# A change to a kernel

A Trainium2 kernel in Tile. Each change is traced through the code before it is run; then its result is given, and at the end why.

## The inputs

From the reference program:

~~~python
D_MODEL = 1024
BATCH = 1
SEQ = 1024
DEPTH = 1
ATT_HEADS = 16
ATT_HEAD_DIM = 64
KV_LATENT = 128
IDX_HEADS = 8
IDX_DIM = 64
TOPK_MAX = 256
Q_BLOCK = 128
REL_BUCKETS = 32
REL_MAX_DIST = 128
SSM_INNER = 2 * D_MODEL
SSM_HEAD_DIM = 64
SSM_HEADS = SSM_INNER // SSM_HEAD_DIM
SSM_GROUPS = 4
SSM_HEADS_PER_GROUP = SSM_HEADS // SSM_GROUPS
SSM_STATE = 128
SSM_CONV = 4
SSM_CHUNK = 128
SSM_XBC = SSM_INNER + 2 * SSM_GROUPS * SSM_STATE
FFN_DIM = 2816
FFN_CONV = 3
EPS = 1e-6
IN_SPLITS = (
    ATT_HEADS * ATT_HEAD_DIM,
    KV_LATENT,
    IDX_HEADS * IDX_DIM,
    IDX_DIM,
    IDX_HEADS,
    SSM_INNER,
    SSM_XBC,
    SSM_HEADS,
    D_MODEL,
    D_MODEL,
)
IN_COLS = sum(IN_SPLITS)
MEM_TOKENS = 256
ROPE_THETA = 10000.0
RMS_EPS = 1e-6
NEG_INF = -1e30
MLA_HEADS = 8
Q_LORA = 256
KV_LORA = 128
MLA_NOPE = 64
MLA_ROPE = 32
MLA_QK = MLA_NOPE + MLA_ROPE
MLA_V = 64
MLA_W = MLA_HEADS * MLA_V
DIFF_HEADS = 4
DIFF_D = 32
DIFF_V = 2 * DIFF_D
MEM_HEADS = 4
def setup_inputs(seed=0):
    out = dict(first_inputs(seed))
    for name, value in second_inputs(seed + 1).items():
        if name != "x":
            out[name + "_2"] = value
    return out
def setup_inputs(seed=0):
    import zlib
    import numpy as np
    out = dict(_drawn_inputs(seed))
    spreads = {}
    factors = {'kv_norm': 5.002,
     'conv_ssm_b': 6.474,
     'conv_ffn_b': 7.479,
     'norm_g_2': 8.0,
     'mla_q_norm_g_2': 8.0,
     'mla_kv_norm_g_2': 8.0,
     'mla_qn_g_2': 8.0,
     'mla_kn_g_2': 8.0,
     'diff_qn_g_2': 8.0,
     'diff_kn_g_2': 8.0,
     'diff_lambda_2': 3.97,
     'diff_subln_g_2': 8.0,
     'mem_norm_g_2': 8.0,
     'mem_qn_g_2': 8.0,
     'mem_kn_g_2': 8.0}
    for name, (base, spread) in spreads.items():
        noise = np.random.default_rng([zlib.crc32(name.encode()), seed]).standard_normal(out[name].shape)
        drawn = base * np.exp(spread * noise) if base else spread * noise
        out[name] = __import__('jax').numpy.asarray(drawn.astype(out[name].dtype))
    for name, factor in factors.items():
        out[name] = (out[name] * factor).astype(out[name].dtype)
    return out
~~~

## The kernel

This version passes the check below. Parts that the changes do not touch are left out, as marked.

~~~python
# ... lines 1 to 4 stand in the diff
import concourse.tile as tile
from concourse import mybir
F32 = mybir.dt.float32
F32R = mybir.dt.float32r
BF16 = mybir.dt.bfloat16
F16 = mybir.dt.float16
I32 = mybir.dt.int32
AF = mybir.ActivationFunctionType
ALU = mybir.AluOpType
AX = mybir.AxisListType
PSUM = bass.MemoryType.PSUM
DRAM = bass.MemoryType.DRAM
S = 1024
NB = 8
NEG = -1e30
TOPK = 256
EPS = 1e-6
# ... lines 22 to 51 left out
def layout(a):
# ... lines 53 to 58 left out
    q, cr, qi, ki, wi, z, xbc, dt, ga, gs = [w[:, o[i]:o[i + 1]] for i in range(10)]
# ... lines 60 to 106 left out
class Build:
    def __init__(self, nc, tc, I, out, dbg=None, stop=None):
        self.nc, self.tc, self.I, self.out = nc, tc, I, out
        self.dbg = dbg or (lambda *a: None)
        self.stop = stop
    def slab(self, name, dt=F32, shape=(128, 1024)):
        return self.sp.tile(list(shape), dt, name=name, tag="slab")
    def t4(self, name, dt=F32, shape=(128, 1024)):
        return self.tp.tile(list(shape), dt, name=name, tag="t4")
    def t2(self, name, dt=F32, shape=(128, 512)):
        return self.tp.tile(list(shape), dt, name=name, tag="t2")
    def sm(self, name, n, dt=F32):
        return self.mp.tile([128, n], dt, name=name, tag=f"m{n}", bufs=2 if n >= 128 else 8)
    def acc(self, name="acc"):
        return self.pa.tile([128, 1024], F32, name=name, tag="acc")
    def b1(self, name="b1"):
        return self.pb.tile([128, 512], F32, name=name, tag="b1")
    def tt(self, o, a, b, op):
        return self.nc.vector.tensor_tensor(o, a, b, op)
    def ts(self, o, a, s1, op0, s2=None, op1=None):
        if op1 is None:
            return self.nc.vector.tensor_scalar(o, a, s1, None, op0)
        return self.nc.vector.tensor_scalar(o, a, s1, s2, op0, op1)
    def stt(self, o, a, s, b, op0, op1):
        return self.nc.vector.scalar_tensor_tensor(out=o, in0=a, scalar=s, in1=b, op0=op0, op1=op1)
    def act(self, o, a, fn, **k):
        return self.nc.scalar.activation(o, a, fn, **k)
# ... lines 134 to 136 left out
    def load_w(self, src, n=1024):
        with self.tc.high_priority():
            raw = self.wp.tile([128, 1024], F32, name="wraw", tag="wraw")
            self.nc.sync.dma_start(raw[:, :n], src)
            hi = self.wp.tile([128, 1024], F32R, name="whi", tag="whi")
# ... lines 142 to 144 left out
    def mm(self, out, l, r, start, stop):
        self.nc.tensor.matmul(out, l, r, start=start, stop=stop)
    def dense(self, src, xs, order=None):
# ... lines 148 to 150 left out
        acc = self.acc("acc")
# ... lines 152 to 163 left out
        for _ in range(3):
# ... lines 165 to 167 left out
    def stats(self, tiles, gains=None):
        out = [self.b1("st") for _ in range(2)]
        ssum, n = None, len(tiles)
        for k, t in enumerate(tiles):
            sq = self.t4("sq")
            self.act(sq, t, AF.Square, **({} if gains is None else dict(scale=gains[:, k:k + 1])))
            if ssum is None:
                ssum = sq
            elif k < n - 1:
                self.tt(ssum, ssum, sq, ALU.add)
        for b in range(NB):
            bs = slice(b * 128, b * 128 + 128)
            for i, x in enumerate((ssum, sq)):
                self.mm(out[b // 4][:, (b % 4) * 128:(b % 4) * 128 + 128], x[:, bs], self.ones, i == 0, i == 1)
        return out
    def mean(self, v, st, cnt, add=EPS):
        for i, ps in enumerate(st):
            self.ts(v[:, 4 * i:4 * i + 4], ps.rearrange("p (b x) -> p b x", x=128)[:, :, 0], 1.0 / cnt, ALU.mult, add, ALU.add)
# ... lines 186 to 197 left out
    def scale_rows(self, dst, src, g, rb):
        for i, ps in enumerate(rb):
            self.stt(dst[:, i * 512:i * 512 + 512], src[:, i * 512:i * 512 + 512], g, ps, ALU.mult, ALU.mult)
    def norm_T(self, tiles, cnt=1024.0):
        v, r = self.sm("ms", 8), self.sm("rinv", 8)
        self.mean(v, self.stats(tiles), cnt)
        self.rsqrt(r, v, 8)
        return self.row_bcast(r)
    def run(self):
        nc, tc, I = self.nc, self.tc, self.I
        with tc.tile_pool(name="const", bufs=1) as self.cp, \
                tc.tile_pool(name="wts", bufs=2) as self.wp, \
                tc.tile_pool(name="slabs", bufs=self.NSLAB) as self.sp, \
                tc.tile_pool(name="t4p", bufs=5) as self.tp4, \
                tc.tile_pool(name="t2p", bufs=6) as self.tp2, \
# ... lines 213 to 219 stand in the diff
            if att is None:
                return
            with tc.tile_pool(name="ph2", bufs=1) as self.cp:
                self.consts2()
                with tc.tile_pool(name="ph1b", bufs=2) as self.fp:
                    self.ffn(att)
                if self.stop:
# ... lines 227 to 233 stand in the diff
        return self.tp4.tile(list(shape), dt, name=name, tag="t4")
    def t2(self, name, dt=F32, shape=(128, 512)):
        return self.tp2.tile(list(shape), dt, name=name, tag="t2")
    def cload(self, name, src, shape, dt=F32):
        t = self.cp.tile(list(shape), dt, name=name)
        self.nc.sync.dma_start(t, src)
        return t
    def load_consts(self):
        I, nc = self.I, self.nc
        with self.tc.high_priority():
            cm = self.cload("cm", I["c_mats"], (128, 7, 128))
        self.ident, self.ones, self.tri = cm[:, 0, :], cm[:, 1, :], cm[:, 2, :]
        self.sel127, self.cdiag, self.bones, self.flip = cm[:, 3, :], cm[:, 4, :], cm[:, 5, :], cm[:, 6, :]
        nm = self.cload("norms", I["norms"], (128, 56))
        self.g_mix, self.g_ffn, self.g_fin, self.g_2, self.g_mem, self.g_ssm = (
            nm[:, 0:8], nm[:, 8:16], nm[:, 16:24], nm[:, 24:32], nm[:, 32:40], nm[:, 40:56])
# ... lines 250 to 254 left out
    def block1(self):
        nc, tc, I = self.nc, self.tc, self.I
# ... lines 257 to 270 left out
        rb = self.norm_T(xt)
# ... lines 272 to 304 left out
        ps = self.acc("ctp")
# ... lines 306 to 313 left out
        self.gD = {k: self.dp.tile([8, 128, 1024], F32, name=k + "D") for k in ("w_ga", "w_gs")}
# ... lines 315 to 323 left out
        sc = {}
# ... lines 325 to 383 left out
    def ffn(self, att):
        nc, I = self.nc, self.I
# ... lines 386 to 391 left out
        for t in range(8):
            a = self.dense(I["w_ao"][t], ah)
            th, ms = self.t4("gal"), self.t4("msl")
# ... lines 395 to 412 left out
        rb = self.norm_T(x1)
# ... lines 414 to 445 left out
        self.x2 = x1
# ... lines 447 to 456 left out
        r0 = (h % 2) * 64
# ... lines 458 to 461 left out
        P = self.cp
# ... lines 463 to 469 left out
        self.act(e, e, AF.Exp, scale=-1.0)
# ... lines 471 to 484 left out
        ps = self.b1("acm")
# ... lines 486 to 507 left out
        at = self.t2("at")
# ... lines 509 to 523 left out
    def ssm_group(self, g, hs):
        nc, I = self.nc, self.I
        X = []
# ... lines 527 to 532 left out
        for c in range(NB):
            cs = slice(c * 128, c * 128 + 128)
            hd = slice(g * 8, g * 8 + 8)
            r0 = c * 32 + g * 8
            sg = self.t4("sg")
            s3 = sg.rearrange("p (h l) -> p h l", h=8)
# ... lines 539 to 588 left out
            for j in range(4):
                src = yd if w is None else w
                self.stt(X[j][:, cs], X[j][:, cs], self.dsk2[:, 4 * g + j:4 * g + j + 1],
                         src[:, j * 128:j * 128 + 128], ALU.mult, ALU.add)
        sq = []
# ... lines 594 to 600 left out
        rb = self.norm_T(X, cnt=512.0)
# ... lines 602 to 606 left out
    def topk(self, sc):
# ... lines 608 to 611 left out
        def T(n, dt=F32):
            return M.tile([128, 6], dt, name=n)
        cnt, s, nt, n255 = T("tk_cnt"), T("tk_s"), T("tk_n"), T("tk_n255")
        cand, tr, ok = T("tk_c", I32), T("tk_t", I32), T("tk_ok", I32)
        jk = self.t2("tk_j", BF16, (128, 1024))
        def count(i, b, scalar, op):
            nc.vector.tensor_scalar(jk[:, :nn[b]], sc[b][:, :nn[b]], scalar, 0.0, op, ALU.add,
                                    accum_out=cnt[:, i:i + 1])
# ... lines 620 to 647 left out
        for i, b in enumerate(bs):
            n = nn[b]
            eq = self.t2("tk_eq", BF16, (128, 1024))
            pre = self.t2("tk_pre", F16, (128, 1024))
# ... lines 652 to 660 left out
    def near_bias(self):
        nc, I = self.nc, self.I
# ... lines 663 to 666 left out
        ps = self.b1("rbp")
# ... lines 668 to 674 left out
        for i in range(4):
# ... lines 676 to 679 left out
            for e in range(2):
                ps = self.b1("nearp")
                self.mm(ps, self.flip, rv[:, e * 512:e * 512 + 512], True, True)
                nc.scalar.copy(t[:, e * 512:e * 512 + 512], ps)
# ... lines 684 to 686 left out
    def merge(*lists):
        out, pos, done = [], [0] * len(lists), [0.0] * len(lists)
        total = [sum(c for c, _ in l) or 1.0 for l in lists]
        while True:
            left = [i for i, l in enumerate(lists) if pos[i] < len(l)]
            if not left:
                return out
            i = min(left, key=lambda i: done[i] / total[i])
            out.append(lists[i][pos[i]])
# ... lines 696 to 703 stand in the diff
    def steps(self, l):
        for _, f in l:
            f()
    def attention1(self, cTD, nearD, mk):
        nc, I = self.nc, self.I
        ct = self.t4("ctl")
# ... lines 710 to 713 left out
        sums = [None] * 8
        st = {}
        def values(hq):
            wvh, wvl = self.load_w(I["wuv"][:, hq * 256:hq * 256 + 256], 256)
            vs = []
# ... lines 719 to 728 left out
        def head(h):
            if h % 4 == 0:
                st["v"] = values(h // 4)
            if h % 2 == 0:
                st["w"] = self.load_w(I["wuk"][:, h * 128:h * 128 + 256], 256)
                sums[h // 2] = self.sm("sums1", 16)
            wkh, wkl = st["w"]
            q = self.stack_q(self.qD, h)
            ps = self.acc("kps")
            for i, (w, c) in enumerate(((wkh, cT[0]), (wkh, cT[1]), (wkl, cT[0]))):
                for t in range(2):
                    self.mm(ps[:, t * 512:t * 512 + 512], w[:, (h % 2) * 128:(h % 2) * 128 + 128],
                            c[:, t * 512:t * 512 + 512], i == 0, i == 2)
            K = (self.slab("kkh", F32R), self.slab("kkl", F32R))
            self.split(ps, *K)
            near = self.t4("near1", F32, (128, 256))
            nc.sync.dma_start(near, nearD[h])
            return q, K, near, st["v"]
        def score(h, g, Ps, b):
            if b == 0:
                st[h] = head(h)
            q, K, near, vs = st[h]
            s3 = sums[h // 2].rearrange("p (b e) -> p b e", e=2)
            n = 128 * (b + 1)
            nfar = max(0, n - 256)
            nr = near
            if b >= 2:
                nr = self.t4("nearm", F32, (128, 256))
                nc.gpsimd.tensor_tensor(nr, near, mk[b][:, nfar:n], ALU.add)
            ps = self.scores([(q, K[0]), (q, K[1])], b, n)
            P = self.slab("P1")
            nm = self.sm("nm", 2)
            if nfar:
                nc.vector.tensor_tensor_reduce(
                    out=P[:, :nfar], in0=ps[:, :nfar], in1=mk[b][:, :nfar], scale=-1.0,
                    scalar=-NEG, op0=ALU.add, op1=ALU.min, accum_out=nm[:, 0:1])
            nc.vector.tensor_tensor_reduce(
                out=P[:, nfar:n], in0=ps[:, nfar:n], in1=nr[:, 256 - (n - nfar):], scale=-1.0,
                scalar=nm[:, 0:1] if nfar else -NEG, op0=ALU.add, op1=ALU.min,
                accum_out=nm[:, 1:2])
            self.act(P[:, :n], P[:, :n], AF.Exp, scale=-1.0, bias=nm[:, 1:2], accum_out=s3[:, b, h % 2:h % 2 + 1])
            Ps.append(P)
        def finish(h, g, o):
            t = h // 2
            if h % 2 == 0 and g == 0:
                att[t] = self.slab("att")
            self.fold(att[t][:, g * 512:g * 512 + 512], o, h % 2)
            if h % 2 == 1 and g == 1:
                self.div_rows(att[t], sums[t])
                self.dbg(f"att{t}", att[t])
        def unit(h, g):
            Ps = []
# ... lines 781 to 787 stand in the diff
        if r is None:
            r = self.sm("rsums", 16)
            nc.vector.reciprocal(r, sums)
        R = self.t4("Rb")
        nc.scalar.copy(R.rearrange("p (a d) -> p a d", d=64), r.unsqueeze(2).to_broadcast([128, 16, 64]))
        for hf in range(2):
            rb = self.b1("Rt")
            for b in range(4):
                nc.tensor.transpose(rb[:, b * 128:b * 128 + 128], R[:, (4 * hf + b) * 128:(4 * hf + b) * 128 + 128], self.ident)
            self.tt(A[:, hf * 512:hf * 512 + 512], A[:, hf * 512:hf * 512 + 512], rb, ALU.mult)
    def consts2(self):
        nc, I = self.nc, self.I
# ... lines 800 to 813 left out
        pf = self.cp.tile([128, 8], F32, name="posf")
# ... lines 815 to 828 left out
        self.cos = self.cp.tile([128, 8, 16], F32, name="cosT")
        self.act(self.sin, r, AF.Sin)
        self.act(k, r, AF.Abs)
        self.ts(k, k, -1.0, ALU.mult, math.pi / 2, ALU.add)
        self.act(self.cos, k, AF.Sin)
        lv = self.t2("lamv", F32, (128, 4, 32))
        nc.sync.dma_start(lv, bcast(I["lam_v"], 128, [[32, 4], [1, 32]]))
        l4 = lv.rearrange("p (a b) d -> p a b d", b=2)
        pr = self.t2("lamp", F32, (128, 2, 32))
        self.tt(pr, l4[:, :, 0, :], l4[:, :, 1, :], ALU.mult)
        ls = self.sm("lams", 2)
        nc.vector.tensor_reduce(ls, pr, AX.X, ALU.add)
        self.act(ls, ls, AF.Exp)
        self.nlam = self.cp.tile([128, 1], F32, name="nlam")
        self.tt(self.nlam, ls[:, 1:2], ls[:, 0:1], ALU.subtract)
# ... lines 844 to 852 stand in the diff
        nc = self.nc
        sq = self.t4("hsq")
        q3 = sq[:, :nh * d].rearrange("p (h d) -> p h d", h=nh)
        self.act(q3, x3, AF.Square)
        v, r = self.sm("hv", nh), self.sm("hr", nh)
        nc.vector.tensor_reduce(v, q3, AX.X, ALU.add)
        self.ts(v, v, 1.0 / d, ALU.mult, EPS, ALU.add)
        self.rsqrt(r, v, nh)
        if scale != 1.0:
            self.ts(r, r, scale, ALU.mult)
        self.tt(x3, x3, r.unsqueeze(2).to_broadcast([128, nh, d]), ALU.mult)
        self.tt(x3, x3, g.unsqueeze(1).to_broadcast([128, nh, d]), ALU.mult)
    def rope(self, x4, b0, nb, nh, out=None):
        out = x4 if out is None else out
        cs = self.cos[:, b0:b0 + nb, :].unsqueeze(2).to_broadcast([128, nb, nh, 16])
# ... lines 868 to 872 left out
        x1, x2 = x4[..., 0:16], x4[..., 16:32]
# ... lines 874 to 879 left out
    def proj_tok(self, hs, srcs):
# ... lines 881 to 892 left out
        outs = []
# ... lines 894 to 899 left out
    def softmax(self, ps, n, mask, sm, P=None):
        nc = self.nc
        P = self.slab("P2") if P is None else P
        nm = self.sm("nm2", 1)
        if mask:
            nc.vector.tensor_tensor_reduce(out=P[:, :n], in0=ps[:, :n], in1=self.cmask[:, 1024 - n:],
                                           scale=-1.0, scalar=-NEG, op0=ALU.add, op1=ALU.min, accum_out=nm)
            self.act(P[:, :n], P[:, :n], AF.Exp, scale=-1.0, bias=nm, accum_out=sm)
        else:
            nc.vector.tensor_reduce(nm, ps[:, :n], AX.X, ALU.max, negate=True)
            self.act(P[:, :n], ps[:, :n], AF.Exp, bias=nm, accum_out=sm)
        return P
    def scores(self, passes, b, n):
        ps = self.acc("s2")
        m = max(n, 256)
        for i, (q, k) in enumerate(passes):
            for t in range(0, m, 512):
                w = max(min(512, m - t), 256)
                self.mm(ps[:, t:t + w], q[:, b * 128:b * 128 + 128], k[:, t:t + w], i == 0, i == len(passes) - 1)
        return ps
    def pv_steps(self, Ps, g, mult, fin, evac, causal=True, nkb=None):
        nkb = 4 * g + 4 if causal else nkb
        st = {}
        def step(j):
            if j == 0:
                st["o"] = self.b1("pv")
            o = st["o"]
            first = max(0, j - 4 * g) if causal else 0
            pt = self.b1("pt2")
            for i in range(first, 4):
                self.nc.tensor.transpose(pt[:, i * 128:i * 128 + 128], Ps[i][:, j * 128:j * 128 + 128], self.ident)
            c = slice(first * 128, 512)
            mult(o, j, evac(j, pt, c, first == 3), c, j == 0, j == nkb - 1)
            if j == nkb - 1:
                fin(o)
        return [(4.0 - (max(0, j - 4 * g) if causal else 0), lambda j=j: step(j)) for j in range(nkb)]
    def pv_split(self, Ps, g, vst, fin):
        def evac(j, pt, c, narrow):
            if narrow:
                pf = self.t2("pf")
                self.nc.scalar.copy(pf[:, c], pt[:, c])
                return [pf]
            p = self.t2("ph2", F32R), self.t2("pl2", F32R)
            self.split(pt[:, c], p[0][:, c], p[1][:, c])
            return p
        def mult(o, j, ps, c, first, last):
            v = vst(j)
            if len(ps) == 1:
                v = v.bitcast(F32)
# ... lines 949 to 966 stand in the diff
        self.nc.scalar.copy(t[r], o[q])
        self.tt(dst[r], o[r], t[r], ALU.add)
    def vsplit(self, dst, src):
        self.split(src, dst[..., 0, :], dst[..., 1, :])
    def project2(self):
        nc, I = self.nc, self.I
        x2 = self.x2
        hs = []
        for k in range(8):
            hi, lo = self.slab("h3h", F32R), self.slab("h3l", F32R)
            self.act(hi, x2[k], AF.Copy, scale=self.gg[:, k:k + 1])
            self.stt(lo, x2[k], self.gg[:, k:k + 1], hi.bitcast(F32), ALU.mult, ALU.subtract)
# ... lines 979 to 994 stand in the diff
        self.ts(v2, v2, EPS, ALU.add)
        self.rsqrt(r2, v2, 8)
        self.tt(r2, r1, r2, ALU.mult)
        self.r1, self.r2 = r1, r2
        self.xfD = self.dp.tile([8, 128, 1024], F32, name="xfD")
        for k in range(8):
            nc.sync.dma_start(self.xfD[k], x2[k])
        self.wkv = self.fp.tile([128, 2, 2, 512], F32R, name="wkv")
        self.zD = self.dp.tile([8, 128, 1024], F32, name="zD")
        self.yD = self.dp.tile([8, 128, 1024], F32, name="yD")
        self.qkD = self.dp.tile([8, 2, 96, 2, 1024], F32, name="qkD")
        self.vD = self.dp.tile([2, 128, 8, 4, 64], F32, name="vD")
        self.dD = self.dp.tile([2, 2, 2, 128, 1024], F32, name="dD")
        self.mD = self.dp.tile([2, 2, 128, 1024], F32, name="mD")
# ... lines 1009 to 1011 left out
        for i, ps in enumerate(self.row_bcast(r2)):
# ... lines 1013 to 1028 left out
        prev = []
        for pr, no in self.mla_heads(0) + self.mla_heads(1):
            r = pr()
            prev.append((no, r))
            if len(prev) == 2:
                if fill:
                    fill.pop(0)()
                f, r = prev.pop(0)
# ... lines 1037 to 1040 left out
        f, r = prev.pop(0)
        f(r)
        for s in mq:
            self.headnorm(s.rearrange("p (h d) -> p h d", d=64), 16, 64, self.g_eq, 0.125)
        self.mem_kv()
        dv = self.proj_tok(hs, I["w_p2"][4])
        self.spill_T(mq, [self.mD[i] for i in range(2)])
# ... lines 1048 to 1055 stand in the diff
        ys = [None] * 8
        order = (6, 7, 4, 5, 0, 1, 2, 3)
        for t in order:
            y = self.t4("yl")
            nc.sync.dma_start(y, self.yD[t])
# ... lines 1061 to 1063 left out
        for t in range(8):
            x = self.slab("xo")
            nc.sync.dma_start(x, self.xfD[t])
            self.stt(x, x, self.g_fin[:, t:t + 1], rb1, ALU.mult, ALU.mult)
            self.dbg(f"xf{t}", x)
# ... lines 1069 to 1071 left out
    def spill_T(self, x, dst):
        for i in range(2):
            tp = self.acc("spT")
            for b in range(NB):
                nc_in = x[b // 4][:, (b % 4) * 256 + i * 128:(b % 4) * 256 + i * 128 + 128]
                self.nc.tensor.transpose(tp[:, b * 128:b * 128 + 128], nc_in, self.ident)
            hl = self.t4("spTh", F32R), self.t4("spTl", F32R)
# ... lines 1079 to 1091 stand in the diff
            m = self.t2("memt")
            nc.sync.dma_start(m[:, :256], I["memT"][k * 128:k * 128 + 128, :])
            self.act(m[:, :256], m[:, :256], AF.Square)
            if k == 0:
                ssum = m
            else:
                self.tt(ssum[:, :256], ssum[:, :256], m[:, :256], ALU.add)
        ps = self.b1("mst")
        for b in range(2):
            self.mm(ps[:, b:b + 1], ssum[:, b * 128:b * 128 + 128], self.ones[:, 0:1], b == 0, b == 1)
        v, r = self.sm("mv_", 2), self.sm("mr_", 2)
        self.ts(v, ps[:, 0:2], 1.0 / 1024, ALU.mult, EPS, ALU.add)
        self.rsqrt(r, v, 2)
        ms = [(self.slab("mh", F32R, (128, 4, 256)), self.slab("ml", F32R, (128, 4, 256))) for _ in range(2)]
# ... lines 1106 to 1125 left out
        self.mvs = self.slab("mvs", F32, (128, 2, 4, 64))
        nc.vector.tensor_copy(self.mvs.rearrange("p b h d -> p b (h d)"), kv[:, :, 256:512])
        kn = self.t2("mkn")
        nc.vector.tensor_copy(kn.rearrange("p (b c) -> p b c", b=2), kv[:, :, 0:256])
        self.headnorm(kn.rearrange("p (h d) -> p h d", d=64), 8, 64, self.g_ek, 1.0)
        self.mkT = self.slab("mkTa", F32R, (128, 2, 512)), self.slab("mkTb", F32R, (128, 2, 512))
        kb4 = kn.rearrange("p (b h o d) -> p b h o d", b=2, h=4, o=1)
        for h in range(4):
            K2 = self.t2("mk2", F32R, (128, 2, 2, 2, 64))
            src = kb4[:, :, h].to_broadcast([128, 2, 2, 64])
            nc.scalar.copy(K2[:, 0], src)
            self.tt(K2[:, 1], src, K2[:, 0].bitcast(F32), ALU.subtract)
            tp = self.pb.tile([128, 512], F32R, name="mkt", tag="b1")
            for a in range(2):
                for b in range(2):
                    nc.tensor.transpose(tp[:, (a * 2 + b) * 128:(a * 2 + b) * 128 + 128],
                                        K2[:, a, b].rearrange("p o d -> p (o d)"), self.ident_r)
# ... lines 1143 to 1224 stand in the diff
            ps = self.b1("dss")
            for b in range(NB):
                self.mm(ps[:, 2 * b:2 * b + 2], sq[:, b * 128:b * 128 + 128], self.bones[:, 0:128:64], b == 0, b == 7)
            self.ts(v, ps[:, 0:16], 1.0 / 64, ALU.mult)
            self.tt(v, v, r0, ALU.mult)
            self.tt(v, v, r0, ALU.mult)
# ... lines 1231 to 1244 stand in the diff
        sq = self.t4("cks")
        v, r = self.sm("ckv", 8), self.sm("ckr", 8)
        s3 = sq.rearrange("p (b d) -> p b d", b=8)
        for s in range(2):
            self.act(s3[:, 4 * s:4 * s + 4], kv_[s][:, :, 0:128], AF.Square)
        nc.vector.tensor_reduce(v, s3, AX.X, ALU.add)
        self.ts(v, v, 1.0 / 128, ALU.mult, EPS, ALU.add)
        self.rsqrt(r, v, 8)
        for s in range(2):
            self.tt(kv_[s][:, :, 0:128], kv_[s][:, :, 0:128],
                    r[:, 4 * s:4 * s + 4].unsqueeze(2).to_broadcast([128, 4, 128]), ALU.mult)
        tp = self.acc("ckt")
        for b in range(NB):
            nc.tensor.transpose(tp[:, b * 128:b * 128 + 128], kv_[b // 4][:, b % 4, 0:128], self.ident)
        kT = (self.slab("ckh", F32R), self.slab("ckl", F32R))
        self.act(kT[0], tp, AF.Copy, scale=self.kvn2)
# ... lines 1261 to 1270 left out
        sq = self.t4("cqs")
# ... lines 1272 to 1280 left out
        qT = []
# ... lines 1282 to 1291 left out
    def mla_heads(self, half):
        nc, I = self.nc, self.I
        qT, kT, kr, krs = self.lat
        ws = {}
        def products(bb):
# ... lines 1297 to 1307 left out
            K = self.slab("mlk", F32, (128, 2, 384))
            vs = self.t2("mlv", F32, (128, 2, 4, 64))
            for e in range(2):
# ... lines 1311 to 1322 left out
                p3 = pk.rearrange("p (h d) -> p h d", h=4)
# ... lines 1324 to 1327 left out
        def norms(bb, q, K):
# ... lines 1329 to 1334 left out
            sq = self.t2("ksq", F32, (128, 8, 64))
# ... lines 1336 to 1338 left out
            v2 = v.rearrange("p (b h) -> p b h", b=2)
# ... lines 1340 to 1342 left out
            self.tt(k3[:, :, 0:64], k3[:, :, 0:64], r.unsqueeze(2).to_broadcast([128, 8, 64]), ALU.mult)
            self.tt(k3[:, :, 0:64], k3[:, :, 0:64], self.g_mk[:, 0:64].unsqueeze(1).to_broadcast([128, 8, 64]), ALU.mult)
            self.tt(k4[..., 64:96], kr[:, 2 * bb:2 * bb + 2].unsqueeze(2).to_broadcast([128, 2, 4, 32]),
                    r.rearrange("p (b h) -> p b h", b=2).unsqueeze(3).to_broadcast([128, 2, 4, 32]), ALU.mult)
            for h in range(4):
                tp = self.b1("mlt")
                for i, x in enumerate((q4, k4)):
                    for e in range(2):
                        nc.tensor.transpose(tp[:96, (2 * i + e) * 128:(2 * i + e) * 128 + 128], x[:, e, h, :], self.ident)
                hl = self.t2("mlth", F32R), self.t2("mltl", F32R)
                self.split(tp[:96], hl[0][:96], hl[1][:96])
                for i in range(2):
                    nc.sync.dma_start(self.qkD[half * 4 + h, i, :, :, bb * 256:bb * 256 + 256],
                                      hl[i][:96].rearrange("p (a c) -> p a c", a=2).bitcast(F32))
# ... lines 1357 to 1401 stand in the diff
def kernel(**inputs):
    from concourse.bass_utils import run_bass_kernel_spmd
    a = {k: np.asarray(v) for k, v in inputs.items()}
    f = layout(a)
    nc = bacc.Bacc("TRN2", target_bir_lowering=False, num_devices=1)
    I = {k: nc.dram_tensor(k, v.shape, mybir.dt.from_np(v.dtype), kind="ExternalInput").ap() for k, v in f.items()}
# ... lines 1408 to 1410 left out
    return np.ascontiguousarray(r.results[0]["outT"].T)[None]
~~~

## The check

Each version is built for the chip and then run in the instruction-level simulator with its race detector on. The run must end, and the outputs must be finite and agree with the reference within bounds. A version can fail by a data race, a semaphore race, a deadlock, NaN or inf, wrong values, a read of memory that it has not written, or a refusal by the build. The simulator fills memory that was never written with NaN and refuses most reads of bytes that still belong to an earlier tile. Tile gives a tile its slot at its first write; tiles of one tag take their slots in the order in which the code first writes them, while other ready work may be reordered; a deadlock over slots is found when the kernel is built. The race detector takes semaphore waits and drains, with what follows from them, as order. Queue order serves between TensorE's matmuls and transposes, except in the row-tile case below; on another engine it does not order a compute instruction's write after an earlier compute instruction's read, whatever the distance. It also counts as data races, when nothing orders them, two engines on one PSUM bank and 32-partition quadrant, reads included; two matmuls from different row tiles of one tiling mode into one bank and quadrant; and two Pool instructions in which different Q7 cores both read or both write the same 16 partitions, the cores being counted from each operand's start partition. A wait on an engine's compute instruction covers its earlier compute instructions. Most reads of SBUF or PSUM bytes last written under another tensor's name are refused, padding included.

## Change 1, to the kernel above

~~~diff
--- before.py
+++ after.py
@@ -1,4 +1,5 @@
 import math
+from contextlib import ExitStack
 import numpy as np
 import concourse.bacc as bacc
 import concourse.bass as bass
@@ -213,7 +214,8 @@
                 tc.tile_pool(name="small", bufs=3) as self.mp, \
                 tc.tile_pool(name="dram", bufs=1, space=DRAM) as self.dp, \
                 tc.tile_pool(name="pacc", bufs=2, space=PSUM) as self.pa, \
-                tc.tile_pool(name="pb1", bufs=4, space=PSUM) as self.pb:
+                ExitStack() as psum:
+            self.pb = psum.enter_context(tc.tile_pool(name="pb1", bufs=4, space=PSUM))
             self.load_consts()
             with tc.tile_pool(name="ph1", bufs=1) as self.cp:
                 att = self.block1()
@@ -227,7 +229,10 @@
                     return
                 with tc.tile_pool(name="ph2b", bufs=1) as self.fp:
                     self.project2()
-                with tc.tile_pool(name="ph2c", bufs=4) as self.fp:
+                psum.close()
+                with tc.tile_pool(name="ph2c", bufs=1) as self.fp, \
+                        tc.tile_pool(name="pb2", bufs=3, space=PSUM) as self.pb, \
+                        tc.tile_pool(name="po", bufs=1, space=PSUM) as self.po:
                     self.mix2()
     NSLAB = 32
     def t4(self, name, dt=F32, shape=(128, 1024)):
@@ -696,8 +701,10 @@
             done[i] += lists[i][pos[i]][0]
             pos[i] += 1
     def chain(self, units):
-        out, prev = [], []
-        for sc, ou in units:
+        out, prev = [(0, units[0][0])], []
+        for n, (_, sc, ou) in enumerate(units):
+            if n + 1 < len(units):
+                out.append((0, units[n + 1][0]))
             out += self.merge(prev, sc)
             prev = ou
         return out + prev
@@ -781,7 +788,7 @@
             return ([(b + 1, lambda b=b: score(h, g, Ps, b)) for b in range(4 * g, 4 * g + 4)],
                     self.pv_split(Ps, g, lambda j: st[h][3][j // 2][:, j % 2, h % 4].rearrange("p a d -> p (a d)"),
                                   lambda o: finish(h, g, o)))
-        self.steps(self.chain([unit(h, g) for h in range(16) for g in range(2)]))
+        self.steps(self.chain([(lambda: None, *unit(h, g)) for h in range(16) for g in range(2)]))
         return att
     def div_rows(self, A, sums, r=None):
         nc = self.nc
@@ -844,9 +851,6 @@
         self.ts(self.nlam, self.nlam, -LAM_INIT, ALU.add)
         self.gg = self.cp.tile([128, 8], F32, name="gg")
         self.tt(self.gg, self.g_fin, self.g_2, ALU.mult)
-        self.g2 = self.cp.tile([128, 8, 2], F32, name="g2")
-        nc.vector.memset(self.g2, 1.0)
-        self.tt(self.g2[:, :, 1], self.g_fin, self.g_fin, ALU.mult)
         self.subg = self.cp.tile([128, 1], F32, name="subg")
         self.ts(self.subg, self.subln, 0.5 * (1.0 - LAM_INIT), ALU.mult)
     def headnorm(self, x3, nh, d, g, scale):
@@ -949,18 +953,41 @@
             for i, p in enumerate(ps):
                 self.mm(o[:, c], v, p[:, c], first and i == 0, last and i == len(ps) - 1)
         return self.pv_steps(Ps, g, mult, fin, evac)
-    def pv32(self, Ps, g, vst, e, fin, causal=True, nkb=None, dve=()):
-        r = slice(e * 64, e * 64 + 64)
-        def evac(j, pt, c, narrow):
-            pf = self.t2("pf")
-            if j in dve:
-                self.nc.vector.tensor_copy(pf[:, c], pt[:, c])
-            else:
-                self.nc.scalar.copy(pf[:, c], pt[:, c])
-            return pf
-        def mult(o, j, pf, c, first, last):
-            self.mm(o[r, c], vst(j), pf[:, c], first, last)
-        return self.pv_steps(Ps, g, mult, lambda o: fin(o[r]), evac, causal, nkb)
+    def pv_pair(self, Ps, g, vst, mid, fin, causal=True, nkb=None):
+        nc = self.nc
+        nkb = 4 * g + 4 if causal else nkb
+        st = {}
+        def moved(j):
+            first = max(0, j - 4 * g) if causal else 0
+            c = slice(first * 128, 512)
+            pf = []
+            for e in range(2):
+                pt = self.b1("pt2")
+                for i in range(first, 4):
+                    nc.tensor.transpose(pt[:, i * 128:i * 128 + 128], Ps[e][i][:, j * 128:j * 128 + 128], self.ident)
+                p = self.t2("pf")
+                if (self.cnt + e) % 2:
+                    nc.vector.tensor_copy(p[:, c], pt[:, c])
+                else:
+                    nc.scalar.copy(p[:, c], pt[:, c])
+                pf.append(p)
+            return c, pf
+        def mult(j, c, pf):
+            if j == 0:
+                st["o"] = self.po.tile([128, 512], F32, name="pvo", tag="o")
+            for e in range(2):
+                self.mm(st["o"][e * 64:e * 64 + 64, c], vst(e, j), pf[e][:, c], j == 0, j == nkb - 1)
+        def step(j):
+            nxt = moved(j) if j < nkb else None
+            if j == nkb - 1:
+                mid()
+            if j:
+                mult(j - 1, *st["p"])
+            st["p"] = nxt
+            if j == nkb:
+                fin(st["o"])
+        return [(4.0 - (max(0, min(j, nkb - 1) - 4 * g) if causal else 0), lambda j=j: step(j)) for j in range(nkb + 1)]
+    cnt = 0
     def fold(self, dst, o, e):
         t = self.t2("fold")
         r, q = slice(e * 64, e * 64 + 64), slice(64 - e * 64, 128 - e * 64)
@@ -979,16 +1006,8 @@
             hs.append((hi, lo))
         r1, r2 = self.cp.tile([128, 8], F32, name="r1"), self.cp.tile([128, 8], F32, name="r2")
         v1, v2 = self.sm("v1", 8), self.sm("v2", 8)
-        ps = self.b1("st")
-        for k in range(8):
-            sq = self.t4("sq")
-            self.act(sq, x2[k], AF.Square)
-            for b in range(NB):
-                self.mm(ps[:, 2 * b:2 * b + 2], sq[:, b * 128:b * 128 + 128], self.g2[:, k, :],
-                        k == 0 and b == 0, k == 7 and b == NB - 1)
-        p3 = ps[:, 0:16].rearrange("p (b m) -> p b m", m=2)
-        self.ts(v1, p3[:, :, 0], 1.0 / 1024, ALU.mult, EPS, ALU.add)
-        self.ts(v2, p3[:, :, 1], 1.0 / 1024, ALU.mult)
+        self.mean(v1, self.stats(x2), 1024)
+        self.mean(v2, self.stats(x2, self.g_fin), 1024, 0.0)
         self.rsqrt(r1, v1, 8)
         self.tt(v2, v2, r1, ALU.mult)
         self.tt(v2, v2, r1, ALU.mult)
@@ -1048,8 +1067,7 @@
         self.dv = [x.rearrange("p (b h d) -> p b h d", b=4, h=4) for x in dv]
     def mix2(self):
         nc, I = self.nc, self.I
-        D = self.chain(self.mem_units() + self.diff_units(self.dv))
-        self.steps(self.merge(self.chain(self.mla_units()), D))
+        self.steps(self.chain(self.mem_units() + self.diff_units(self.dv) + self.mla_units()))
         rb1 = self.slab("rb1")
         for i, ps in enumerate(self.row_bcast(self.r1)):
             nc.scalar.copy(rb1[:, i * 512:i * 512 + 512], ps)
@@ -1079,13 +1097,38 @@
             self.split(tp, *hl)
             for a in range(2):
                 self.nc.sync.dma_start(dst[i][a], hl[a].bitcast(F32))
-    def ystore(self, t, O):
-        self.nc.sync.dma_start(self.yD[t], O)
-        self.dbg(f"Y{t}", O)
-    def zload(self, t):
-        z = self.t4("zl")
-        self.nc.sync.dma_start(z, self.zD[t])
+    def p_tiles(self, g, n=2):
+        if g == 0:
+            s = [self.slab("P2", F32, (128, 2, 512)) for _ in range(4)]
+            return [[x[:, e] for x in s] for e in range(2)]
+        return [[self.slab("P2") for _ in range(4)] for _ in range(2)]
+    def rows_of(self, r):
+        R = self.fp.tile([128, 512], F32, name="Rr", tag="Rr")
+        self.nc.scalar.copy(R.rearrange("p (a d) -> p a d", d=64), r.unsqueeze(2).to_broadcast([128, 8, 64]))
+        return R
+    def rows_T(self, R):
+        rb = self.b1("Rt")
+        for b in range(4):
+            self.nc.tensor.transpose(rb[:, b * 128:b * 128 + 128], R[:, b * 128:b * 128 + 128], self.ident)
+        return rb
+    def zload(self, t, g):
+        z = self.fp.tile([128, 512], F32, name="zl", tag="zl", bufs=2)
+        self.nc.sync.dma_start(z, self.zD[t, :, g * 512:g * 512 + 512])
         return z
+    def gate_fin(self, t, g, st):
+        def mid():
+            rb = self.rows_T(st["R"])
+            self.stt(st["z"], st["z"], 0.5, rb, ALU.mult, ALU.mult)
+        def fin(o):
+            self.tt(st["z"], o, st["z"], ALU.mult)
+            self.nc.sync.dma_start(self.yD[t, :, g * 512:g * 512 + 512], st["z"])
+            self.dbg(f"Y{t}_{g}", st["z"])
+        return mid, fin
+    def sums_done(self, st, t, g):
+        r = self.sm("rsum", 8)
+        self.nc.vector.reciprocal(r, st["s"])
+        st["R"] = self.rows_of(r)
+        st["z"] = self.zload(t, g)
     def mem_kv(self):
         nc, I = self.nc, self.I
         for k in range(8):
@@ -1143,82 +1186,54 @@
             nc.scalar.copy(self.mkT[h // 2][:, h % 2], tp.bitcast(F32))
     def mem_units(self):
         nc = self.nc
-        st = {}
-        def head(h):
-            if h % 2 == 0:
-                st["s", h // 2] = self.sm("sums3", 16)
-            qT = self.slab("mqT", F32R)
-            r0 = (h % 2) * 64
-            nc.sync.dma_start(qT.bitcast(F32), self.mD[h // 2, :, r0:r0 + 64, :])
-            return qT
-        def score(h, g, Ps, b):
-            if b == 0:
-                st[h] = head(h)
-            if b == 4 * g:
-                P = self.slab("Pm", F32, (128, 4, 256))
-                Ps += [P[:, i] for i in range(4)]
-            qT, kT = st[h], self.mkT[h // 2][:, h % 2]
-            s3 = st["s", h // 2].rearrange("p (b e) -> p b e", e=2)
-            ps = self.b1("ms")
-            for i in range(2):
-                self.mm(ps[:, :256], qT[:, b * 128:b * 128 + 128], kT[:, i * 256:i * 256 + 256], i == 0, i == 1)
-            self.softmax(ps, 256, False, s3[:, b, h % 2:h % 2 + 1], Ps[b % 4])
-        def finish(h, g, o):
-            if h % 2 == 0 and g == 0:
-                st["O", h // 2] = self.slab("Ymem")
-            O = st["O", h // 2]
-            nc.scalar.copy(O[(h % 2) * 64:(h % 2) * 64 + 64, g * 512:g * 512 + 512], o)
-            if h % 2 == 1 and g == 1:
-                self.gated(6 + h // 2, O, st["s", h // 2])
-        def unit(h, g):
-            Ps = []
-            return ([(2, lambda b=b: score(h, g, Ps, b)) for b in range(4 * g, 4 * g + 4)],
-                    self.pv32(Ps, g, lambda j: self.mvs[:, j, h], h % 2, lambda o: finish(h, g, o), False, 2))
-        return [unit(h, g) for h in range(4) for g in range(2)]
-    def gated(self, t, O, sums):
-        self.stt(O, O, 0.5, self.zload(t), ALU.mult, ALU.mult)
-        self.div_rows(O, sums)
-        self.ystore(t, O)
+        def unit(t, g):
+            st = {}
+            gs = slice(g * 512, g * 512 + 512)
+            def load():
+                st["q"] = self.slab("mqT", F32R, (128, 2, 512))
+                for e in range(2):
+                    nc.sync.dma_start(st["q"][:, e].bitcast(F32), self.mD[t, :, e * 64:e * 64 + 64, gs])
+            def score(i):
+                if i == 0:
+                    st["s"] = self.sm("sums3", 8)
+                if i % 2 == 0:
+                    st["P", i // 2] = self.slab("Pm", F32, (128, 2, 2, 256))
+                s3 = st["s"].rearrange("p (b e) -> p b e", e=2)
+                ps = self.acc("ms").rearrange("p (e x) -> p e x", e=2)[:, :, :256]
+                for e in range(2):
+                    for a in range(2):
+                        self.mm(ps[:, e], st["q"][:, e, i * 128:i * 128 + 128], self.mkT[t][:, e, a * 256:a * 256 + 256],
+                                a == 0, a == 1)
+                nm = self.sm("nm3", 2)
+                nc.vector.tensor_reduce(nm, ps, AX.X, ALU.max, negate=True)
+                P = st["P", i // 2][:, i % 2]
+                for e in range(2):
+                    self.act(P[:, e], ps[:, e], AF.Exp, bias=nm[:, e:e + 1], accum_out=s3[:, i, e:e + 1])
+                    Ps[e].append(P[:, e])
+                if i == 3:
+                    self.sums_done(st, 6 + t, g)
+            Ps = [[], []]
+            return load, [(2, lambda i=i: score(i)) for i in range(4)], \
+                self.pv_pair(Ps, g, lambda e, j: self.mvs[:, j, 2 * t + e], *self.gate_fin(6 + t, g, st), False, 2)
+        return [unit(t, g) for t in range(2) for g in range(2)]
     def diff_norm(self, x, g, sc):
         for s in range(2):
             self.headnorm(x[s].rearrange("p (h d) -> p h d", d=32), 32, 32, g, sc)
             self.rope(x[s].rearrange("p (b h d) -> p b h d", b=4, h=8), 4 * s, 4, 8)
     def diff_units(self, vs):
         nc = self.nc
-        st = {}
-        def stacked(i, m):
-            T = self.slab("dT", F32R)
-            r0 = (m % 4) * 32
-            src = self.dD[i, m // 4, :, r0:r0 + 32, :]
+        keys, outs, sums = {}, {}, {}
+        def stacked(T, i, m, c):
+            src = self.dD[i, m // 4, :, (m % 4) * 32:(m % 4) * 32 + 32, c]
             for e in range(2):
                 for a in range(2):
                     o = (2 * a + e if i == 0 else 2 * e + a) * 32
                     nc.sync.dma_start(T[o:o + 32].bitcast(F32), src[a])
-            return T
-        def score(h, g, Ps, b):
-            if b == 0:
-                st[h] = [(stacked(0, 2 * h + m), stacked(1, 2 * h + m)) for m in range(2)]
-                if h % 2 == 0:
-                    st["r", h // 2] = self.sm("r0", 16)
-            T = st[h]
-            r03 = st["r", h // 2].rearrange("p (b e) -> p b e", e=2)
-            n = 128 * (b + 1)
-            s0, s1, rho = r03[:, b, h % 2:h % 2 + 1], self.sm("s1", 1), self.sm("rho", 1)
-            P0 = self.softmax(self.scores([T[0]], b, n), n, True, s0)
-            P1 = self.softmax(self.scores([T[1]], b, n), n, True, s1, self.t4("Pd"))
-            nc.vector.reciprocal(s1, s1)
-            self.stt(rho, s0, self.nlam, s1, ALU.mult, ALU.mult)
-            self.stt(P0[:, :n], P1[:, :n], rho, P0[:, :n], ALU.mult, ALU.add)
-            Ps.append(P0)
-        def finish(h, g, o):
-            if h % 2 == 0 and g == 0:
-                st["O", h // 2] = self.slab("Ydiff")
-            O = st["O", h // 2]
-            nc.scalar.copy(O[(h % 2) * 64:(h % 2) * 64 + 64, g * 512:g * 512 + 512], o)
-            if not (h % 2 == 1 and g == 1):
-                return
+        def norm(t):
+            O = outs[t]
             r0 = self.sm("r0i", 16)
-            nc.vector.reciprocal(r0, st["r", h // 2])
+            for g in range(2):
+                nc.vector.reciprocal(r0[:, 8 * g:8 * g + 8], sums[t, g])
             sq = self.t4("dsq")
             self.act(sq, O, AF.Square)
             v, r_ = self.sm("dv_", 16), self.sm("dr_", 16)
@@ -1231,14 +1246,53 @@
             self.ts(v, v, EPS, ALU.add)
             self.rsqrt(r_, v, 16)
             self.tt(r_, r_, r0, ALU.mult)
-            self.stt(O, O, self.subg, self.zload(4 + h // 2), ALU.mult, ALU.mult)
-            self.div_rows(O, None, r_)
-            self.ystore(4 + h // 2, O)
-        def unit(h, g):
-            Ps = []
-            return ([(b + 1, lambda b=b: score(h, g, Ps, b)) for b in range(4 * g, 4 * g + 4)],
-                    self.pv32(Ps, g, lambda j: vs[j // 4][:, j % 4, h], h % 2, lambda o: finish(h, g, o)))
-        return [unit(h, g) for h in range(4) for g in range(2)]
+            for g in range(2):
+                gs = slice(g * 512, g * 512 + 512)
+                z = self.zload(4 + t, g)
+                R = self.rows_of(r_[:, 8 * g:8 * g + 8])
+                self.stt(O[:, gs], O[:, gs], self.subg, z, ALU.mult, ALU.mult)
+                self.tt(O[:, gs], O[:, gs], self.rows_T(R), ALU.mult)
+                nc.sync.dma_start(self.yD[4 + t, :, gs], O[:, gs])
+                self.dbg(f"Y{4 + t}_{g}", O[:, gs])
+        def unit(t, g):
+            st = {}
+            Ps = [[], []]
+            def load():
+                if g == 0:
+                    keys[t] = []
+                    for m in range(4):
+                        k = self.slab("dKT", F32R)
+                        stacked(k, 1, 4 * t + m, slice(0, 1024))
+                        keys[t].append(k)
+                st["q"] = []
+                for e in range(2):
+                    q = self.slab("dQT", F32R, (128, 2, 512))
+                    for m in range(2):
+                        stacked(q[:, m], 0, 4 * t + 2 * e + m, slice(g * 512, g * 512 + 512))
+                    st["q"].append(q)
+            def score(i):
+                if i == 0:
+                    for e, p in enumerate(self.p_tiles(g)):
+                        Ps[e] += p
+                    sums[t, g] = self.sm("r0", 8)
+                r03 = sums[t, g].rearrange("p (b e) -> p b e", e=2)
+                n = 128 * (4 * g + i + 1)
+                for e in range(2):
+                    s0, s1, rho = r03[:, i, e:e + 1], self.sm("s1", 1), self.sm("rho", 1)
+                    P0 = self.softmax(self.scores([(st["q"][e][:, 0], keys[t][2 * e])], i, n), n, True, s0, Ps[e][i])
+                    P1 = self.softmax(self.scores([(st["q"][e][:, 1], keys[t][2 * e + 1])], i, n), n, True, s1, self.t4("Pd"))
+                    nc.vector.reciprocal(s1, s1)
+                    self.stt(rho, s0, self.nlam, s1, ALU.mult, ALU.mult)
+                    self.stt(P0[:, :n], P1[:, :n], rho, P0[:, :n], ALU.mult, ALU.add)
+            def fin(o):
+                if g == 0:
+                    outs[t] = self.slab("Ydiff")
+                nc.scalar.copy(outs[t][:, g * 512:g * 512 + 512], o)
+                if g == 1:
+                    norm(t)
+            return load, [(4 * g + i + 1, lambda i=i: score(i)) for i in range(4)], \
+                self.pv_pair(Ps, g, lambda e, j: vs[j // 4][:, j % 4, 2 * t + e], lambda: None, fin)
+        return [unit(t, g) for t in range(2) for g in range(2)]
     def mla_latents(self, cq, ck):
         nc = self.nc
         kv_ = [s.rearrange("p (b d) -> p b d", b=4) for s in ck]
@@ -1357,45 +1411,45 @@
         return [(lambda bb=bb: products(bb), lambda r, bb=bb: norms(bb, *r)) for bb in range(4)]
     def mla_units(self):
         nc = self.nc
-        st = {}
-        def head(h):
-            if h % 4 == 0:
-                st["v"] = []
-                for s in range(2):
-                    v = self.slab("mlvl", F32, (128, 4, 4, 64))
-                    nc.sync.dma_start(v, self.vD[h // 4, :, 4 * s:4 * s + 4])
-                    st["v"].append(v)
-            if h % 2 == 0:
-                st["s", h // 2] = self.sm("sums2", 16)
-            TT = []
-            for i in range(2):
-                p = (self.slab("mlth", F32R), self.slab("mltl", F32R))
+        keys, vals = {}, {}
+        def unit(t, g):
+            st = {}
+            Ps = [[], []]
+            def load():
+                if g == 0:
+                    if t % 2 == 0:
+                        vals[t // 2] = []
+                        for s in range(2):
+                            v = self.slab("mlvl", F32, (128, 4, 4, 64))
+                            nc.sync.dma_start(v, self.vD[t // 2, :, 4 * s:4 * s + 4])
+                            vals[t // 2].append(v)
+                    keys[t] = []
+                    for h in (2 * t, 2 * t + 1):
+                        p = (self.slab("mlkh", F32R), self.slab("mlkl", F32R))
+                        for a in range(2):
+                            nc.sync.dma_start(p[a][:96].bitcast(F32), self.qkD[h, a, :, 1, :])
+                        keys[t].append((p[0][:96], p[1][:96]))
+                st["q"] = []
+                for h in (2 * t, 2 * t + 1):
+                    q = self.slab("mlq", F32R, (128, 2, 512))
+                    nc.sync.dma_start(q[:96].bitcast(F32), self.qkD[h, :, :, 0, g * 512:g * 512 + 512].rearrange("a p c -> p a c"))
+                    st["q"].append(q[:96])
+            def score(i):
+                if i == 0:
+                    for e, p in enumerate(self.p_tiles(g)):
+                        Ps[e] += p
+                    st["s"] = self.sm("sums2", 8)
+                s3 = st["s"].rearrange("p (b e) -> p b e", e=2)
+                n = 128 * (4 * g + i + 1)
                 for e in range(2):
-                    nc.sync.dma_start(p[e][:96].bitcast(F32), self.qkD[h, e, :, i, :])
-                TT.append((p[0][:96], p[1][:96]))
-            return TT, st["v"]
-        def score(h, g, Ps, b):
-            if b == 0:
-                st[h] = head(h)
-            (qh, ql), (kh, kl) = st[h][0]
-            s3 = st["s", h // 2].rearrange("p (b e) -> p b e", e=2)
-            n = 128 * (b + 1)
-            ps = self.scores([(qh, kh), (qh, kl), (ql, kh)], b, n)
-            P = self.fp.tile([128, 512], F32, name="Ph", tag="half") if g == 0 else None
-            Ps.append(self.softmax(ps, n, True, s3[:, b, h % 2:h % 2 + 1], P))
-        def finish(h, g, o):
-            if h % 2 == 0 and g == 0:
-                st["O", h // 2] = self.slab("Ymla")
-            O = st["O", h // 2]
-            nc.scalar.copy(O[(h % 2) * 64:(h % 2) * 64 + 64, g * 512:g * 512 + 512], o)
-            if h % 2 == 1 and g == 1:
-                self.gated(h // 2, O, st["s", h // 2])
-        def unit(h, g):
-            Ps = []
-            return ([(b + 1, lambda b=b: score(h, g, Ps, b)) for b in range(4 * g, 4 * g + 4)],
-                    self.pv32(Ps, g, lambda j: st[h][1][j // 4][:, j % 4, h % 4], h % 2, lambda o: finish(h, g, o),
-                              dve=(1, 3, 5)))
-        return [unit(h, g) for h in range(8) for g in range(2)]
+                    q, (kh, kl) = st["q"][e], keys[t][e]
+                    ps = self.scores([(q[:, 0], kh), (q[:, 0], kl), (q[:, 1], kh)], i, n)
+                    self.softmax(ps, n, True, s3[:, i, e:e + 1], Ps[e][i])
+                if i == 3:
+                    self.sums_done(st, t, g)
+            return load, [(4 * g + i + 1, lambda i=i: score(i)) for i in range(4)], \
+                self.pv_pair(Ps, g, lambda e, j: vals[t // 2][j // 4][:, j % 4, 2 * (t % 2) + e], *self.gate_fin(t, g, st))
+        return [unit(t, g) for t in range(4) for g in range(2)]
 def program(nc, I, out, dbg=None, stop=None):
     with tile.TileContext(nc, schedule_with_timeline_sim=True) as tc:
         Build(nc, tc, I, out, dbg, stop).run()
~~~

### Trace

1. The hunks, in order.
- `run`: `pb1` (4 PSUM banks) is closed before `mix2`; `pb2` (3 banks, tag b1) and `po` (1 bank) replace it; `ph2c` drops to bufs=1.
- `chain`: units become (load, score, out); the load of unit n+1 is issued before merge(out n-1, score n).
- `attention1`: empty loads added.
- `g2` removed; `project2` uses `stats` and `mean` twice.
- `pv32` becomes `pv_pair`: two heads, `pt2` (b1), `pf` (t2, 6 slots), `pvo` in `po`.
- `mix2`: one serial chain.
- New `p_tiles` (slab, 32 slots), `rows_of` (Rr), `rows_T` (b1), `gate_fin`, `sums_done` (m8); `zload` is rewritten (zl, 2 slots).
- `mem_units`, `diff_units` and `mla_units` are rewritten per head pair t and half g.

2. PSUM total: pacc 2 tiles x 2 banks = 4, pb2 3, po 1, which is 8 banks. `ph2c` went from 4 x 2 KiB to Rr 2 KiB + zl 2 x 2 KiB = 6 KiB, so SBUF shrinks. Does any helper in `mix2` hold more than 3 b1 tiles? `row_bcast` returns 2, both copied to `rb1`. The dense lines are left out.

3. `stats(x2)`: `ssum` is sq0 and gathers k=1..6, `sq` ends as k=7, and both enter the matmul, so all 8 tiles are summed. Block b opens with start in the shared bank and closes (i=0,1) before block b+1 clears the bits; data of finished blocks stays. `mean` takes column 0 of each 128 block: token sums on partitions. With `scale=gains[:, k:k+1]`, Square gives (g_fin·x)^2, the old g2 column. `add=0.0` leaves v2 without EPS, and `self.ts(v2, v2, EPS, ALU.add)` adds it later. Live tiles: 2 b1 and 2 t4 per call.

4. `pv_pair`, PSUM groups. Head e writes partitions `e*64:e*64+64` of one bank, with start at j=0. The Trainium skill, PSUM — Partial Sum Buffer, states that the zero region is the bank on the quadrants written, so head 1 (quadrants 2,3) does not clear head 0 (quadrants 0,1). Both contract over 128 rows, so they are column tiles, not row tiles. For g=0: j=0 writes columns 0:512, j=3 columns 384:512, all accumulated onto set bits. For g=1: nkb=8, j=0..4 full width, j=7 `first`=3. `Ps[e][3][:, 896:1024]` was written with n=1024. For g=0, i=0, `first` skips every block past n=128, so no unwritten P is read.

5. `pf` slots: step j writes 2 new `pf` and then multiplies the 2 of step j-1, so 4 of 6 are live. Score steps allocate no t2; `rsqrt` is left out. `pt2`: each is copied by one engine only (e=0 scalar, e=1 vector, as `cnt` is 0) and released at once. `pvo` has 1 slot: `fin(st["o"])` of unit n is traced before the first `mult` of unit n+1, since outs are serial in `chain`.

6. Rr (1 slot) and zl (2 slots) across units: can unit n+1 take a slot that unit n frees only later in trace order? `sums_done` runs at score i=3. `merge(prev, sc)` picks the lower done fraction, and ties go to prev.
- Mem out costs 4,4,3 (`causal` False gives 4,4,4), total 12; mid is in step 1. Scores 2,2,2,2. Order: p0 (.33), s0, s1 (.5), p1 with mid, s2 (.75), p2 with fin, s3. Mid precedes the new Rr.
- MLA out g=0: costs 4,3,2,1,1, total 11; scores 5,6,7,8, total 26. p0 .36, s0 .19, s1 .42, p1 .64, s2 .69, p2 .82, then s3 (.69 < .82), then p3 with mid.
Here s3 writes the new Rr before `mid` of the older unit reads the old Rr through `rows_T(st["R"])`.

7. Follow that case. Unit A is MLA (t=0, g=0), unit B is (0,1). Rr_B's copy on ScalarE needs the only Rr slot, which is released after A's `rows_T` transposes. These need a b1 tile `Rt`, whose first write comes after the two `pt2` of `moved(3)` in tag order. The first `pt2` is evacuated by `nc.scalar.copy`. The scheduler may reorder other ready work, so the waiting Rr_B copy need not block that ScalarE copy; the copy shares no tag with Rr. `pt2` needs Ps of A (done) and free b1 slots (step 2's were copied). `pf` needs t2 slots, and 4 of 6 are in use. `Rt` then gets the third bank, `mid` runs, and Rr is released. No tag order puts `pt2`, `pf` or `Rt` after Rr_B, because score steps of MLA use acc, slab, m1, m8, Rr and zl only. `zl_B` takes the second slot. The cycle does not close: Rr_B waits, and then proceeds.

8. Out g=1 against scores g=0: costs 4,4,4,4,4,3,2,1,1, total 27; scores 1,2,3,4, total 10. s3 is issued once prev exceeds .6, which is after p4 (.74), again before mid at p7. The steps p5..p7 depend only on the older unit, as in step 7. zl: z_A is live until fin, z_B is written now, and z_C comes in the next merge, after fin A. Diff (1,1) out against MLA (0,0) scores is harder: s3 takes Rr and zl for MLA (0,0), then p8 runs `fin` and `norm(1)`, which calls `rows_of` twice.

9. That case in full. Trace order of tag Rr: Rr_M (MLA (0,0), s3), then Rr_n0 and Rr_n1 in `norm`. Rr_M is read only in `mid` of MLA (0,0), at out step 3, which is traced in the next merge. Rr_n0 must wait for that release. `mid` needs `Rt` from tag b1. In b1 order, `rows_T(R)` of `norm` for g=0 comes first, and its first write is a transpose of Rr_n0. The `pt2` tiles of MLA (0,0) and its `Rt` are later tiles of tag b1, first written in code order, so they wait for that transpose. The cycle: Rr_n0 write waits for Rr_M release, which waits for `Rt` of MLA `mid`, which waits for the first write of norm's `Rt`, which waits for Rr_n0. zl repeats it: z_M, z_n0 fill both slots, and z_n1 waits only for z_n0. Check of the order: after p4 prev is .74 and scores stand at s2 done .6, so s3 goes before p5..p8. Diff (0,1) is followed by diff (1,0), which has no `sums_done`, so only this seam has the cycle.

10. Remaining places, briefly. Mem `mD[t, :, e*64:e*64+64, gs]` is (2,64,512) into 128 partitions, as the old load was. The two mem groups sit in separate banks of `acc`. Column layout (b, e) of `r0[:, 8g:8g+8]` matches `rows_of`. `scores` with n=128 reads 256 key columns, all loaded. m8 has 8 slots; `sums[t,0]` lives until `norm`, within that count.

11. Weighing. Steps 2 to 5 and 10 close. Step 9 gives a slot cycle through the single Rr slot and the first-write order of tag b1. It follows from trace order alone, so it holds on every schedule and is found at build, before any race or value could show. A slab count over 32 would end the same way. The forecast is a deadlock at the seam between diff (1,1) and MLA (0,0).

Verdict before the run: it deadlocks (chance of passing: 7 in 100).

### Result

The version deadlocked.

~~~text
DeadlockException: Deadlock detected!
Tile whi_24517 (needed by I-24519, InstTensorCopy from kernel.py::136) is waiting for a slot of tag 'whi' (without tag= or offset=, a tile's tag is its name) of pool 'wts' (bufs=2); all of that tag's slots are held by whi_24397, whi_24457.
Tile wraw_24635 (needed by I-24636, InstDMACopy from kernel.py::141) is waiting for a slot of tag 'wraw' (without tag= or offset=, a tile's tag is its name) of pool 'wts' (bufs=2); all of that tag's slots are held by wraw_24515, wraw_24575.
Tile zl_23274 (needed by I-23275, InstDMACopy from kernel.py::1116) is waiting for a slot of tag 'zl' (without tag= or offset=, a tile's tag is its name) of pool 'ph2c' (bufs=2); all of that tag's slots are held by zl_22860, zl_23104.
Tile Rr_22936 (needed by I-22937, InstTensorCopy from kernel.py::1107) is waiting for a slot of tag 'Rr' (without tag= or offset=, a tile's tag is its name) of pool 'ph2c' (bufs=1); all of that tag's slots are held by Rr_22858.
Tile mlq_23336 (needed by I-23337, InstDMACopy from kernel.py::1435) is waiting for a slot of tag 'slab' of pool 'slabs' (bufs=32); all of that tag's slots are held by P2_22730, P2_22731, P2_22732, P2_22733, P2_22984, P2_22985, P2_22986, P2_22987, P2_22988, P2_22989, P2_22990, P2_22991, P2_23144, P2_23145, P2_23146, P2_23147, Ydiff_22710, mlkh_22958, mlkh_22962, mlkh_23326, mlkh_23330, mlkl_22959, mlkl_22963, mlkl_23327, mlkl_23331, mlq_23126, mlq_23128, mlq_23334, mlvl_22488, mlvl_22490, mlvl_23322, mlvl_23324.
Tile s2_23381 (needed by I-23382, InstMatmult from kernel.py::147) is waiting for a slot of tag 'acc' of pool 'pacc' (bufs=2); all of that tag's slots are held by s2_23361, s2_23371.
If the tiles on a line above must be live at the same time, raise bufs= for their tag or give some of them another tag.
  line 1463, in kernel: program(nc, I, out)
  line 1454, in program: with tile.TileContext(nc, schedule_with_timeline_sim=True) as tc:
~~~

## Trying a fix

Step 9 found it: Rr_22858 of MLA (0,0) holds the only slot, while Rr_22936 of norm waits ahead of the Rt that its release needs. The zl, slab, acc, whi and wraw lines follow. A repair must supply a second Rr slot in rows_of, for both users.

~~~diff
--- before.py
+++ after.py
@@ -1104,5 +1104,5 @@
         return [[self.slab("P2") for _ in range(4)] for _ in range(2)]
     def rows_of(self, r):
-        R = self.fp.tile([128, 512], F32, name="Rr", tag="Rr")
+        R = self.fp.tile([128, 512], F32, name="Rr", tag="Rr", bufs=2)
         self.nc.scalar.copy(R.rearrange("p (a d) -> p a d", d=64), r.unsqueeze(2).to_broadcast([128, 8, 64]))
         return R
~~~

While MLA (0,0) keeps one Rr, both norm tiles pass through the other in turn, so their transposes free b1 and mid can run. The pool ph2c grows to 8 KiB, what it held before the change. Counted from printed lines, mix2 needs at most about 29 of 32 slabs, and zl needs two slots. A value fault or a race behind the deadlock remains possible, but the traced layouts agree. Chance of passing: 80 in 100.

The patched version passed the check.

The run confirms the second slot: `norm` can write its `Rr` while the MLA tile waits for `mid`. The patch cures the fault for the check and gives up no overlap, only 2 KiB per partition, back to the 8 KiB of before. The try's "must" is too strong: a tag of its own for `norm` in `rows_of` would also break the cycle, though that was not run. The forecast's slab count takes the `dv` tiles as slabs, a guess at left-out lines of `proj_tok`. The patched version was not run on a chip.

## Why change 1 failed

The deciding rule is the check's: tiles of one tag are first written in code order. A tile that is held across a merge therefore needs a slot beyond those of the work traced before its last reader, where that reader has to wait for that work.

Before the change, `div_rows` wrote `Rb` from tag `t4` with five slots and traced its transposes directly after it, inside one `finish`. No such tile was held from a score step to an out step of a later merge. `sums_done` introduced that hold.

On a chip. The build stops while the instructions are being ordered, so no program exists and nothing reaches a chip.

The trace in hindsight. Step 9 decided it with the real cause, and the merge fractions of steps 6 and 8 recount correctly.

Step 6, "Mem out costs 4,4,3", is false: the costs are 4,4,4, as its bracket corrects. Step 9, "zl repeats it", is false: the `zl` tiles of `norm` are read by an `stt` that needs no `Rr`, so they can be released, and the patched version passes with `bufs=2` of `zl` unchanged.

Step 2 rested on `row_bcast` and step 5 on `rsqrt`, both partly a matter of left-out lines. The patched version changes no slab and no `pv_pair` matmul, so its pass settles the slab doubt of step 11 and supports step 4 in the simulator. Step 7's claim, that the seam inside MLA closes with one `Rr` slot, was not run alone.

To carry over. When a change interleaves step lists of different units that share a tag, run the merge by hand at every kind of seam, and count the tag's slots there. Check that the holder's last reader does not need a tile whose tag order puts it behind work that waits for that slot.
